# A change to a kernel

A Trainium2 kernel in Tile. Each change is traced through the code before it is run; then its result is given, and at the end why.

## The inputs

From the reference program:

~~~python
D_MODEL = 1024
BATCH = 1
SEQ = 2048
DEPTH = 1
N_MIXERS = 2
HEAD_DIM = 64
MIX_WIDTH = 3 * D_MODEL // 4
MEM_WIDTH = D_MODEL - MIX_WIDTH
MEM_HEADS = 4
MEM_HEAD_DIM = MEM_WIDTH // MEM_HEADS
MEM_TOKENS = 256
RWKV_HEADS = MIX_WIDTH // HEAD_DIM
DECAY_LORA = 64
ICLR_LORA = 64
GATE_LORA = 128
RWKV_COLS = 3 * MIX_WIDTH + DECAY_LORA + ICLR_LORA + GATE_LORA
RWKV_IN = RWKV_COLS + MEM_WIDTH
DIFF_HEADS = MIX_WIDTH // (2 * HEAD_DIM)
DIFF_IN = 3 * MIX_WIDTH + MEM_WIDTH
D_FF = 4 * D_MODEL
N_RWKV_LAYERS = (DEPTH + N_MIXERS - 1) // N_MIXERS
N_DIFF_LAYERS = DEPTH // N_MIXERS
Q_BLOCK = 128
RMS_EPS = 1e-6
GN_EPS = 64e-5
kernel_name = "rwkv7_diffattn_alibi_memxattn_hybrid"
~~~

The reference program's inputs, by name, type and shape:

~~~text
x: float32 [1, 2048, 1024]
mem: float32 [1, 256, 1024]
norm_mix_g: float32 [1, 1024]
norm_ffn_g: float32 [1, 1024]
w_out: float32 [1, 1024, 1024]
w_ff1: float32 [1, 1024, 4096]
w_ff2: float32 [1, 4096, 1024]
mem_norm_g: float32 [1024]
w_mem_kv: float32 [1024, 512]
mem_q_norm_g: float32 [1, 64]
mem_k_norm_g: float32 [1, 64]
rw_in: float32 [1, 1024, 2816]
rw_mu: float32 [1, 2560]
rw_w0: float32 [1, 768]
rw_w2: float32 [1, 64, 768]
rw_a0: float32 [1, 768]
rw_a2: float32 [1, 64, 768]
rw_g2: float32 [1, 128, 768]
rw_k_k: float32 [1, 768]
rw_k_a: float32 [1, 768]
rw_r_k: float32 [1, 12, 64]
rw_lnx_g: float32 [1, 768]
rw_lnx_b: float32 [1, 768]
df_in: float32 [0, 1024, 2560]
df_q_norm_g: float32 [0, 2, 64]
df_k_norm_g: float32 [0, 2, 64]
df_lq1: float32 [0, 64]
df_lk1: float32 [0, 64]
df_lq2: float32 [0, 64]
df_lk2: float32 [0, 64]
df_subln_g: float32 [0, 128]
~~~

## The kernel

This version passes the check below. Parts that the changes do not touch are left out, as marked.

~~~python
import math
from contextlib import ExitStack
import concourse.bass as bass
import concourse.tile as tile
from concourse import mybir
from concourse.masks import make_identity
from concourse._compat import with_exitstack
F32 = mybir.dt.float32
F32R = mybir.dt.float32r
BF16 = mybir.dt.bfloat16
AF = mybir.ActivationFunctionType
ALU = mybir.AluOpType
AX = mybir.AxisListType
TC = dict(schedule_with_timeline_sim=True)
PSUM = bass.MemoryType.PSUM
DRAM = bass.MemoryType.DRAM
P = 128
T = 2048
D = 1024
KB = D // P
NG = 4
G = T // NG
MW = 768
NB = MW // P
NH = 12
HD = 64
MH = 4
MT = 256
DFF = 4096
NPB = 22
C = 64
NPAIR = T // P
WQ = 4
WBUF = 8
SLB = 7
PARTS = (96, 64, 0)
XB = 2
NST = 22
UPX = 3000
UPM = 3000
UPS = 400
LAG = 3
PAIR_RANKS = 640
CUTS = [0, 3.17, 8.01, 11.51, 12.67, 13.54, 14.66, 15.27, 15.84]
SPAN = list(zip(CUTS, CUTS[1:]))
KAPPA = math.exp(-0.5) / 2.0
RMS_EPS = 1e-6
GN_EPS = 64e-5
@with_exitstack
def hybrid_layer(
    ctx: ExitStack,
    tc: tile.TileContext,
    x, mem, g_mix, g_ffn, w_out, w_ff1, w_ff2, g_mem, w_mem_kv, q_g, k_g,
    rw_in, rw_mu, rw_w0, rw_w2, rw_a0, rw_a2, rw_g2, rw_k_k, rw_k_a, rw_r_k,
    rw_lnx_g, rw_lnx_b, out,
):
# ... lines 57 to 60 left out
    dram = ctx.enter_context(tc.tile_pool(name="dram", bufs=1, space=DRAM))
    cst = ctx.enter_context(tc.tile_pool(name="cst", bufs=1))
    ident = cst.tile([P, P], F32, name="ident")
    make_identity(nc, ident)
    nhalf = cst.tile([P, 16], F32, name="nhalf")
    nc.vector.memset(nhalf, -0.5)
    def rsqrt_mean(pool, ssum, n, count, eps, tag):
        t0 = pool.tile([ssum.shape[0], n], F32, tag=tag + "m", name=tag + "m")
        nc.vector.tensor_scalar(t0, ssum, 1.0 / count, eps, ALU.mult, ALU.add)
        t1 = pool.tile([ssum.shape[0], n], F32, tag=tag + "r", name=tag + "r")
        nc.gpsimd.tensor_tensor(t1, t0, nhalf[: ssum.shape[0], :n], op=ALU.pow)
        return t1
    def split(src, hi, lo, gain=None):
        if gain is None:
            nc.scalar.copy(hi, src)
            nc.vector.tensor_tensor(lo, src, hi.bitcast(F32), op=ALU.subtract)
        else:
            nc.scalar.activation(hi, src, AF.Copy, scale=gain)
            nc.vector.scalar_tensor_tensor(lo, src, gain, hi.bitcast(F32), ALU.mult, ALU.subtract)
    def mm3_steps(ps, wh, wl, xh, xl, nk):
        for k in range(nk):
            for i, (a, b) in enumerate(((wh, xh), (wh, xl), (wl, xh))):
                nc.tensor.matmul(ps, a(k), b(k), start=(k == 0 and i == 0), stop=(k == nk - 1 and i == 2))
            yield
    def mm3(*args):
        for _ in mm3_steps(*args):
            pass
    rank = {}
    def dense(first, last, *steps):
        kept = tc.cur_priority
        pos = lambda q: rank["base"] + (q + LAG) * PAIR_RANKS
# ... lines 92 to 101 left out
        tc.cur_priority = kept
    def mixed(a, b, na, nb):
        b, due = iter(b), 0
        for s in a:
            yield s
            due += nb
            if due >= na:
                due -= na
                next(b, None)
        yield from b
    rk_d = [dram.tile([2 * NB, P, G], F32, name=f"rk_d{g}") for g in range(NG)]
    v_d = [dram.tile([G, MW], F32, name=f"v_d{g}") for g in range(NG)]
    lin_d = [dram.tile([2, P, G], F32, name=f"lin_d{g}") for g in range(NG)]
    sg_d = [dram.tile([P, G], F32, name=f"sg_d{g}") for g in range(NG)]
    q_d = [dram.tile([2, P, G], F32, name=f"q_d{g}") for g in range(NG)]
    mem_d = [dram.tile([P, 2, G], F32, name=f"mem_d{g}") for g in range(NG)]
    mix_d = [dram.tile([P, NB, G], F32, name=f"mix_d{g}") for g in range(NG)]
    x2_d = [dram.tile([G, D], F32, name=f"x2_d{g}") for g in range(NG)]
    def rows_norm(pool, src, dst, junk):
        ss = pool.tile([P, 1], F32, tag="nss", name="nss")
        nc.scalar.activation(junk, src, AF.Square, accum_out=ss)
        rstd = rsqrt_mean(pool, ss, 1, D, RMS_EPS, "n")
        nc.vector.tensor_scalar_mul(dst, src, rstd)
    def to_T(ps_pool, tag, src, dst):
        for h in range(2):
            pt = ps_pool.tile([P, 4, P], F32, tag=tag, name="pt")
            for i in range(4):
                k = 4 * h + i
                nc.tensor.transpose(pt[:, i, :], src[:, k * P : (k + 1) * P], ident)
            split(pt, *dst[h])
            yield
    def halves(hi, lo, tsl):
        return [(hi[h][:, :, tsl], lo[h][:, :, tsl]) for h in range(2)]
    def gain_col(pool, src, name):
        t = pool.tile([P, KB], F32, name=name)
        nc.sync.dma_start(t, src.rearrange("(k p) -> p k", p=P))
        return t
    psx = ctx.enter_context(tc.tile_pool(name="psx", bufs=3, space=PSUM))
    bstk = ctx.enter_context(ExitStack())
    cb = bstk.enter_context(tc.tile_pool(name="b_c", bufs=1))
    ld = bstk.enter_context(tc.tile_pool(name="b_ld", bufs=1))
    pr = bstk.enter_context(tc.tile_pool(name="b_pr", bufs=1))
    ck = bstk.enter_context(tc.tile_pool(name="b_ck", bufs=4))
    mx = bstk.enter_context(tc.tile_pool(name="b_mx", bufs=1))
    st = bstk.enter_context(tc.tile_pool(name="b_st", bufs=3))
    psa = bstk.enter_context(tc.tile_pool(name="b_pa", bufs=2, space=PSUM))
    psc = bstk.enter_context(tc.tile_pool(name="b_pc", bufs=1, space=PSUM))
    psz = bstk.enter_context(tc.tile_pool(name="b_pz", bufs=1, space=PSUM))
    psy = bstk.enter_context(tc.tile_pool(name="b_py", bufs=1, space=PSUM))
    def col(src, name):
        t = cb.tile([P, NB], F32, name=name)
        nc.sync.dma_start(t, src.rearrange("(b p) -> p b", p=P))
        return t
    flat = lambda a: a.rearrange("p b t -> p (b t)")
    chunked = lambda a: a.rearrange("p b (c t) -> p b c t", c=2)
    heads = lambda a: a.rearrange("p (h d) -> p h d", d=HD)
    bycol = lambda a: a.rearrange("p (b two d) -> p two b d", two=2, d=HD)
    bc = lambda a: a.unsqueeze(2).to_broadcast([a.shape[0], a.shape[1], HD])
    K = {}
    def scan_setup():
# ... lines 162 to 164 left out
        K["ka2"] = ka2 = cb.tile([P, NB], F32, name="ka2")
        nc.vector.tensor_scalar_mul(ka2, kac, 0.5)
        K["ka1"] = ka1 = cb.tile([P, NB], F32, name="ka1")
        nc.vector.tensor_scalar(ka1, kac, -0.5, 1.0, ALU.mult, ALU.add)
        K["lgr"] = lgr = cb.tile([P, MW], F32, name="lgr")
        nc.sync.dma_start(lgr, rw_lnx_g.to_broadcast([P, MW]))
        K["lora"], K["lob"] = [], []
        for which, (w2, w0) in enumerate(((rw_w2, rw_w0), (rw_a2, rw_a0))):
            src = pr.tile([P, MW], F32, tag="kk", name="lsrc")
            for o in range(2):
                nc.sync.dma_start(src[o * HD : (o + 1) * HD], w2[0])
            wt = cb.tile([P, MW], F32R, name=f"lora{which}")
            lo = pr.tile([P, MW], F32R, tag="EM", name="llo")
# ... lines 178 to 184 left out
        K["sel2"] = sel2 = cb.tile([96 + NH, MW], BF16, name="sel2")
# ... lines 186 to 193 left out
        K["rn3"] = rn3 = cb.tile([96 + NH, P], BF16, name="rn3")
        nc.gpsimd.memset(rn3, 0.0)
        K["g2s"] = g2s = cb.tile([P, MW], F32, name="g2s")
        nc.sync.dma_start(g2s, rw_g2[0])
        K["rkm"] = rkm = cb.tile([P, NB, 2], F32, name="rkm")
# ... lines 199 to 202 left out
        K["sel1"] = sel1 = cb.tile([P, NB * NH], F32, name="sel1")
# ... lines 204 to 206 left out
        K["msk"] = msk = cb.tile([P, P], F32, name="msk")
# ... lines 208 to 213 left out
        K["rst"] = rst = cb.tile([P, 2 * P], F32, name="rst")
        nc.vector.memset(rst, 1.0)
        nc.vector.memset(rst.rearrange("p (a c) -> p a c", c=C)[:, :, 0], 0.0)
        zrow = K["zrow"] = dram.tile([2, 512], F32, name="zrow")
        ztmp = pr.tile([1, 512], F32, tag="zt", name="ztmp")
# ... lines 219 to 222 left out
        K["E"] = cb.tile([P, NB, 2, C + 1], F32, name="E")
        K["Z"] = [cb.tile([P, NB, 2 * C], F32, name=f"Z{i}") for i in range(3)]
        K["te2"] = [cb.tile([P, NB, 32], F32, name=f"te2{i}") for i in range(2)]
# ... lines 226 to 228 left out
        S = st.tile([P, NB, HD], F32, tag="S", name="S")
        nc.vector.memset(S, 0.0)
        return S
    def head(h):
        return (h % 2) * NB + h // 2
    def prepare(p):
        tc.cur_priority -= UPS
        g, t0 = p // 4, (p % 4) * P
        tsl = slice(t0, t0 + P)
        R = ld.tile([P, NB, P], F32, name="R")
        nc.sync.dma_start(R, rk_d[g][:NB, :, tsl].rearrange("b p t -> p b t"))
        KT = ld.tile([P, NB, P], F32, name="KT")
        nc.sync.dma_start(KT, rk_d[g][NB:, :, tsl].rearrange("b p t -> p b t"))
        if p % 2 == 0:
            L = ld.tile([P, 2, 2, 2 * P], F32R, name="lin")
# ... lines 244 to 247 left out
        pss = psa.tile([96 + NH, P], F32, tag="a", name="pss")[96:]
        for b in range(NB):
            sq = pr.tile([P, P], F32, tag="sq", name="sq", bufs=2)
# ... lines 251 to 253 left out
        rn2 = pr.tile([96 + NH, P], F32, name="rn2")[96:]
# ... lines 255 to 257 left out
        mid = pr.tile([96 + NH, P], BF16, name="mid")[96:]
# ... lines 259 to 263 left out
        if p % 2 == 0:
            K["th"] = []
            for which in range(2):
                t = pr.tile([P, 2, NB, P], F32, name=f"th{which}")
                for b in range(NB):
                    if b % 2 == 0:
                        pz = psa.tile([P, 2, 2 * P], F32, tag="a", name="pl")
# ... lines 271 to 281 left out
        E = K["E"]
        nc.scalar.activation(E[:, :, :, 1:], chunked(cs), AF.Exp, scale=-KAPPA)
        EM = pr.tile([P, NB, P], F32, name="EM")
        nc.scalar.activation(EM, cs, AF.Exp, scale=KAPPA)
        kk = pr.tile([P, NB, P], F32, name="kk")
# ... lines 287 to 289 left out
        BK = []
        for c in range(2):
            BK.append(pr.tile([P, NB, 2 * C], F32, tag="BK", name="BK", bufs=2))
            ch[c]["WV"] = wv = ck.tile([P, MW], F32, name="WV", bufs=3)
# ... lines 294 to 297 left out
        for hb in range(2):
            pn = psa.tile([P, 3, P], F32, tag="a", name="pn")
# ... lines 300 to 315 left out
        for c in range(2):
            d = ch[c]
            cc = slice(c * C, c * C + C)
            d["AR"] = AR = ck.tile([P, NB, 2 * C], F32, name="AR", bufs=4)
            nc.vector.tensor_tensor(AR[:, :, :C], kk[:, :, cc], E[:, :, c, :C], op=ALU.mult)
            nc.vector.tensor_tensor(AR[:, :, C:], R[:, :, cc], E[:, :, c, 1:], op=ALU.mult)
            d["ec"] = ec = ck.tile([P, NB], F32, name="ec")
            nc.scalar.copy(ec, E[:, :, c, C])
        nd = dram.tile([2, 2, NH, 32, 32], F32, tag="nd", name="nd", bufs=3)
        for c in range(2):
            d = ch[c]
            d["PT"] = PT = ck.tile([P, NH, 2 * C], F32, name="PT", bufs=4)
            for hb in range(2):
                pps = [psa.tile([P, 3, 2 * C], F32, tag="a", name="pp") for _ in range(2)]
# ... lines 330 to 344 left out
        psb = psz.tile([P, NH], F32, tag="z", name="psb")
# ... lines 346 to 350 left out
        bs = pr.tile([P, NH], F32, name="bs", bufs=2)
        nc.scalar.copy(bs, psb)
        tc.cur_priority += UPS
        Ti = pr.tile([96, 32, 32], F32, name="Ti")
        for par in range(2):
            nc.sync.dma_start(Ti[48 * par : 48 * par + 48], nd.rearrange("b c i s t -> (b c i) s t"))
        for c in range(2):
            ch[c]["BKT"] = BKT = ck.tile([P, MW], F32, name="BKT", bufs=3)
            for q in range(2):
                pb = psz.tile([P, 3, P], F32, tag="z", name="pb")
# ... lines 361 to 363 left out
        Zw = pr.tile([96, 16, 32], F32, name="Zw")
# ... lines 365 to 367 left out
        zt = pr.tile([96, 16, 32], F32, name="zt")
# ... lines 369 to 378 left out
        zdr = dram.tile([2, 2, NH, 32, 32], F32, tag="zdr", name="zdr", bufs=3)
# ... lines 380 to 383 left out
        for c in range(2):
# ... lines 385 to 390 left out
            te = pr.tile([32, NH, 32], F32, name="te")
# ... lines 392 to 395 left out
            pe = psz.tile([P, NB, 32], F32, tag="z", name="pe")
# ... lines 397 to 402 left out
            pe = psz.tile([P, NB, 32], F32, tag="z", name="pe2")
# ... lines 404 to 411 left out
    def scan(d, S):
        states = []
        for c in range(2):
            e = d["ch"][c]
            AR, PT, WV, Z, BKT = (e[n] for n in ("AR", "PT", "WV", "Z", "BKT"))
# ... lines 417 to 419 left out
            rhs = pr.tile([P, NB, HD], F32, tag="rhs", name="rhs")
            pc = psc.tile([P, NB, HD], F32, tag="c", name="prhs")
# ... lines 422 to 426 left out
            pc = psc.tile([P, NB, HD], F32, tag="c", name="pw")
# ... lines 428 to 433 left out
            pS = psc.tile([P, NB, HD], F32, tag="c", name="pS")
# ... lines 435 to 438 left out
            Sn = st.tile([P, NB, HD], F32, tag="S", name="S")
            nc.vector.tensor_tensor(Sn, S, pS, op=ALU.add)
            nc.vector.tensor_tensor(Sn, Sn, bc(e["ec"]), op=ALU.mult)
            S = Sn
        return S, states
    def post(p, d, states):
        g, t0 = p // 4, (p % 4) * P
        SG = ld.tile([P, P], F32, name="SG")
        nc.sync.dma_start(SG, sg_d[g][:, t0 : t0 + P])
        Vn = ld.tile([P, MW], F32, name="Vn")
        nc.sync.dma_start(Vn, v_d[g][t0 : t0 + P, :])
        yc = mx.tile([P, NH, HD], F32, name="yc")
        yq = yc.rearrange("p (b two) d -> p two b d", two=2)
        for q in range(2):
            py = psy.tile([P, NB, HD], F32, tag="y", name=f"py{q}")
# ... lines 454 to 466 left out
        bst = mx.tile([P, NH, 6], F32, name="bst")
        for h in range(NH):
            nc.vector.bn_stats(bst[:, h, :], yc[:, h, :])
        mean, dm, var = (mx.tile([P, NH], F32, name=n) for n in ("mean", "dm", "var"))
        nc.vector.tensor_tensor(mean, bst[:, :, 1], bst[:, :, 4], op=ALU.add)
        nc.vector.tensor_tensor(dm, bst[:, :, 1], bst[:, :, 4], op=ALU.subtract)
        nc.vector.tensor_tensor(var, bst[:, :, 2], bst[:, :, 5], op=ALU.add)
        nc.vector.scalar_tensor_tensor(dm, dm, HD / 4.0, dm, ALU.mult, ALU.mult)
        nc.vector.tensor_tensor(var, var, dm, op=ALU.add)
        rstd = rsqrt_mean(mx, var, NH, HD, GN_EPS, "y")
        nc.vector.scalar_tensor_tensor(mean, mean, -0.5, rstd, ALU.mult, ALU.mult)
        nc.gpsimd.tensor_tensor(yc, yc, bc(rstd), op=ALU.mult)
        nc.gpsimd.tensor_tensor(yc, yc, bc(mean), op=ALU.add)
        nc.gpsimd.tensor_tensor(yc, yc, heads(K["lgr"]), op=ALU.mult)
        bonus = heads(Vn)
        nc.gpsimd.tensor_tensor(bonus, bonus, bc(d["bs"]), op=ALU.mult)
        nc.gpsimd.tensor_tensor(yc, yc, bonus, op=ALU.add)
        yf = yc.rearrange("p h d -> p (h d)")
        mixT = mx.tile([P, NB, P], F32, name="mixT")
        for q in range(2):
            bsl = slice(3 * q, 3 * q + 3)
            pt = psy.tile([P, 3, P], F32, tag="y", name="pty")
            for i in range(3):
                b = 3 * q + i
                nc.tensor.transpose(pt[:, i, :], yf[:, b * P : (b + 1) * P], ident)
            for i in range(3):
                b = 3 * q + i
                nc.scalar.activation(mixT[:, b, :], pt[:, i, :], AF.Identity, bias=K["lbc"][:, b : b + 1])
            pg = psy.tile([P, 3, P], F32, tag="y", name="pg")
            for i in range(3):
                b = 3 * q + i
                nc.tensor.matmul(pg[:, i, :], K["g2s"][:, b * P : (b + 1) * P], SG,
                                 start=True, stop=True)
            nc.vector.tensor_tensor(mixT[:, bsl, :], mixT[:, bsl, :], pg, op=ALU.mult)
        nc.sync.dma_start(mix_d[g][:, :, t0 : t0 + P], mixT)
    astk = ctx.enter_context(ExitStack())
    xp = astk.enter_context(tc.tile_pool(name="a_x", bufs=1))
    wp = astk.enter_context(tc.tile_pool(name="a_w", bufs=WBUF))
    ep = astk.enter_context(tc.tile_pool(name="a_e", bufs=2))
    gmc = gain_col(cst, g_mix[0], "gmc")
    gfc = gain_col(cst, g_ffn[0], "gfc")
    gm = gain_col(cst, g_mem, "gm")
    muc = xp.tile([P, 20], F32, name="muc")
    nc.sync.dma_start(muc, rw_mu[0].rearrange("(b p) -> p b", p=P))
    omc = xp.tile([P, 20], F32, name="omc")
    nc.vector.tensor_scalar(omc, muc, -1.0, 1.0, ALU.mult, ALU.add)
    last = [xp.tile([P, 20], F32, name=f"last{i}") for i in range(2)]
    w_d = [dram.tile([P, WQ, 2, KB // WQ, P], F32, name=f"w_d{b}") for b in range(NPB)]
    def small(shape, name, dt=F32):
        return ep.tile(shape, dt, tag="sl", name=name, bufs=SLB)
    def weights():
        n = KB // WQ
        w = [wp.tile([P, 2, n, P], F32R, tag="w", name="w") for _ in range(WQ)]
        return w, lambda k: w[k // n][:, 0, k % n, :], lambda k: w[k // n][:, 1, k % n, :]
    def operands(name):
        return [xp.tile([P, 4, G], F32R, tag=name, name=name, bufs=2) for _ in range(2)]
    def xrows(name):
        return xp.tile([P, D], F32, tag="xt", name=name, bufs=XB)
    def load_w(w, src, copy=None, idle=False):
        n = KB // WQ
        for i, t in enumerate(w):
            ws = (ck.tile([P, n, P], F32, tag=("AR", "BKT", "WV")[i % 3], name="ws", bufs=(4, 3, 3)[i % 3]) if idle
                  else small([P, n, P], "ws"))
            nc.sync.dma_start(ws, src[i * n * P : (i + 1) * n * P, :].rearrange("(k p) c -> p k c", p=P))
            for j in range(n):
                k = i * n + j
                split(ws[:, j], t[:, 0, j], t[:, 1, j], gmc[:, k : k + 1])
            if copy is not None:
                nc.sync.dma_start(copy[:, i], t.bitcast(F32))
    def weights256(src, gain=None):
        w = []
        for k2 in range(KB // 2):
            ws = small([P, 2, 256], "ws")
            nc.sync.dma_start(ws, src[2 * k2 * P : (2 * k2 + 2) * P, :].rearrange("(k p) n -> p k n", p=P))
            for k in range(2):
                w.append(wp.tile([P, 2, 256], F32R, tag="w", name="wo"))
                kk = 2 * k2 + k
                split(ws[:, k], w[-1][:, 0], w[-1][:, 1], None if gain is None else gain[:, kk : kk + 1])
        return w
    def rows_mm(po, th, tl, w):
        for k in range(KB):
            for t in range(2):
                for i, (a, b) in enumerate(((th, 0), (th, 1), (tl, 0))):
                    nc.tensor.matmul(po[:, t, :], a(k, t), w[k][:, b],
                                     start=(k == 0 and i == 0 and t == 0),
                                     stop=(k == KB - 1 and i == 2 and t == 1))
            yield
    def project(g):
        xh, xl = operands("xh"), operands("xl")
        for tt in range(4):
            tc.cur_priority -= UPX
            xt = ck.tile([P, D], F32, tag="PT", name="xt", bufs=4) if g == 0 else xrows("xt")
            r0 = g * G + tt * P
            nc.sync.dma_start(xt, x[r0 : r0 + P, :])
            rows_norm(xp, xt, xt, xp.tile([P, D], BF16, name="junk"))
# ... lines 562 to 568 left out
        for b in range(NPB):
# ... lines 570 to 575 left out
            pz = psx.tile([P, G], F32, tag="x", name="pz")
# ... lines 577 to 585 left out
    def shift_store(g, b, pz):
        sl = small([P, G], "sl")
        if b >= 20:
            nc.scalar.copy(sl, pz)
            nc.sync.dma_start(q_d[g][b - 20], sl)
            return None
        mu = muc[:, b : b + 1]
        nc.scalar.activation(sl, pz, AF.Copy, scale=omc[:, b : b + 1])
        nc.vector.scalar_tensor_tensor(sl[:, 1:], pz[:, : G - 1], mu, sl[:, 1:], ALU.mult, ALU.add)
        if g > 0:
            nc.vector.scalar_tensor_tensor(
                sl[:, 0:1], last[(g + 1) % 2][:, b : b + 1], mu, sl[:, 0:1], ALU.mult, ALU.add)
        if g < NG - 1:
            nc.vector.tensor_copy(last[g % 2][:, b : b + 1], pz[:, G - 1 : G])
        if b < 12:
            nc.sync.dma_start(rk_d[g][b], sl)
        elif b < 18:
            def rows():
                pt = psx.tile([P, 4, P], F32, tag="x", name="pv")
                for tt in range(4):
                    nc.tensor.transpose(pt[:, tt, :], sl[:, tt * P : (tt + 1) * P], ident)
                vt = small([P, 4, P], "vt")
                nc.scalar.copy(vt, pt)
                c0 = (b - 12) * P
                nc.sync.dma_start(v_d[g][:, c0 : c0 + P].rearrange("(t p) c -> p t c", p=P), vt)
            return rows
        elif b == 18:
            nc.scalar.activation(sl[:HD, :], sl[:HD, :], AF.Tanh)
            hi, lo = small([P, G], "lih", F32R), small([P, G], "lil", F32R)
            split(sl, hi, lo)
            nc.sync.dma_start(lin_d[g][0], hi.bitcast(F32))
            nc.sync.dma_start(lin_d[g][1], lo.bitcast(F32))
        else:
            nc.scalar.activation(sl, sl, AF.Tanh, scale=0.5)
            nc.vector.tensor_scalar(sl, sl, 0.5, 0.5, ALU.mult, ALU.add)
            nc.sync.dma_start(sg_d[g], sl)
        return None
    kTm = cst.tile([P, 2, MT], F32, name="kTm")
    vm = cst.tile([P, 2, MH * HD], F32, name="vm")
    sel3 = cst.tile([P, 2], F32, name="sel3")
    def memory_setup():
        nc.vector.memset(sel3, 0.0)
        nc.vector.memset(sel3[:HD, 0:1], 1.0)
        nc.vector.memset(sel3[HD:, 1:2], 1.0)
        qk = small([P, 3, HD], "qk")
        nc.sync.dma_start(qk[:, 0, :], q_g.to_broadcast([P, HD]))
        nc.sync.dma_start(qk[:, 1, :], k_g.to_broadcast([P, HD]))
        gqk = qk[:, 2, :]
        nc.vector.scalar_tensor_tensor(gqk, qk[:, 0, :], HD**-0.5, qk[:, 1, :], ALU.mult, ALU.mult)
        mh = [ck.tile([P, 4, MT], F32R, tag="PT", name="mh", bufs=4) for _ in range(2)]
        ml = [ck.tile([P, 4, MT], F32R, tag="PT", name="ml", bufs=4) for _ in range(2)]
        for mb in range(2):
            mt = xrows("mt")
            nc.sync.dma_start(mt, mem[mb * P : (mb + 1) * P, :])
            rows_norm(xp, mt, mt, xp.tile([P, D], BF16, name="junk"))
            msl = slice(mb * P, (mb + 1) * P)
            yield from to_T(psx, "x", mt, [(mh[h][:, :, msl], ml[h][:, :, msl]) for h in range(2)])
        for part in range(2):
            w = weights256(w_mem_kv[:, part * 256 : part * 256 + 256], gm)
            pk = psx.tile([P, 2, 256], F32, tag="x", name="pk")
            yield from rows_mm(pk, lambda k, mb: mh[k // 4][:, k % 4, mb * P : (mb + 1) * P],
                               lambda k, mb: ml[k // 4][:, k % 4, mb * P : (mb + 1) * P], w)
            if part == 1:
                nc.scalar.copy(vm, pk)
                break
            kraw = small([P, 2 * MH, HD], "kraw")
            ksq = small([P, 2 * MH, HD], "ksq")
            nc.scalar.copy(kraw.rearrange("p h d -> p (h d)"), pk.rearrange("p m c -> p (m c)"))
            nc.scalar.activation(ksq, kraw, AF.Square)
            kss = xp.tile([P, 2 * MH], F32, name="kss")
            nc.vector.tensor_reduce(kss, ksq, axis=AX.X, op=ALU.add)
            krs = rsqrt_mean(xp, kss, 2 * MH, HD, RMS_EPS, "k")
            nc.vector.tensor_tensor(kraw, kraw, bc(krs), op=ALU.mult)
            nc.vector.tensor_tensor(kraw, kraw, gqk.unsqueeze(1).to_broadcast([P, 2 * MH, HD]), op=ALU.mult)
            pkt = psx.tile([P, 2, MT], F32, tag="x", name="pkt")
            for i in range(4):
                nc.tensor.transpose(pkt[:, i % 2, (i // 2) * P : (i // 2 + 1) * P],
                                    kraw[:, 2 * i : 2 * i + 2, :].rearrange("p h d -> p (h d)"), ident)
            nc.scalar.copy(kTm, pkt)
            yield
    def mem_attention(g, t0):
# ... lines 667 to 670 left out
        pq = psx.tile([P, MH], F32, tag="x", name="pq")
# ... lines 672 to 677 left out
        mxs = xp.tile([P, MH], F32, name="mxs")
        den = xp.tile([P, MH], F32, name="den")
        rden = xp.tile([P, MH], F32, name="rden")
        pes = []
        pzs = [psx.tile([P, 2, MT], F32, tag="x", name="psco") for _ in range(2)]
# ... lines 683 to 686 left out
        for hh in range(2):
# ... lines 688 to 701 left out
        for hh in range(2):
            pp = psx.tile([P, 2, 2, P], F32, tag="x", name="ppt")
# ... lines 704 to 710 left out
        po = psx.tile([P, 2, P], F32, tag="x", name="po")
# ... lines 712 to 719 left out
    def output(g, parts=(0, 1)):
# ... lines 721 to 733 left out
        for qq in range(4):
            csl = slice(qq * 256, (qq + 1) * 256)
            w = weights256(w_out[0][:, csl])
            for t2 in parts:
# ... lines 738 to 741 left out
                po = psx.tile([P, 2, 256], F32, tag="x", name="pout")
                yield from rows_mm(po, lambda k, t: mh[k // 4][:, k % 4, r0 + t * P : r0 + (t + 1) * P],
                                   lambda k, t: ml[k // 4][:, k % 4, r0 + t * P : r0 + (t + 1) * P], w)
                nc.vector.tensor_tensor(xr, xr, po, op=ALU.add)
                nc.sync.dma_start(x2_d[g][r0 : r0 + 256, csl].rearrange("(t p) c -> p t c", p=P), xr)
    def memory(*groups):
        for g in groups:
            for tt in range(4):
                yield from mem_attention(g, tt * P)
    for _ in mixed(project(0), memory_setup(), 184, 21):
        pass
    S = scan_setup()
    rank["base"] = tc.cur_priority
    nxt = prepare(0)
    dense(*SPAN[0], (project(1), 184))
    dense(*SPAN[1], (mixed(project(2), memory(0), 184, 24), 208))
    dense(*SPAN[2], (mixed(project(3), memory(1, 2), 184, 48), 232))
    for p in range(NPAIR):
        d = nxt
        S, states = scan(d, S)
        if p + 1 < NPAIR:
            nxt = prepare(p + 1)
        post(p, d, states)
        if p == 3:
            dense(*SPAN[3], (mixed(output(0), memory(3), 64, 24), 88))
        elif p in (7, 11):
            dense(*SPAN[p // 4 + 3], (output(p // 4), 64))
        elif p in (13, 15):
            dense(*SPAN[p // 2], (output(3, (p // 2 % 2,)), 32))
    tc.cur_priority = rank["base"] + 20 * PAIR_RANKS
    astk.close()
    bstk.close()
    tp = ctx.enter_context(tc.tile_pool(name="c_t", bufs=2, reuse_waits="tile"))
    xs = ctx.enter_context(tc.tile_pool(name="c_x", bufs=2, reuse_waits="tile"))
    wp2 = ctx.enter_context(tc.tile_pool(name="c_w", bufs=2, reuse_waits="tile"))
    hp = ctx.enter_context(tc.tile_pool(name="c_h", bufs=4, reuse_waits="tile"))
    ac = ctx.enter_context(tc.tile_pool(name="c_acc", bufs=9, reuse_waits="tile"))
    psu = ctx.enter_context(tc.tile_pool(name="c_ps", bufs=2, space=PSUM, reuse_waits="tile"))
    pso = ctx.enter_context(tc.tile_pool(name="c_py", bufs=3, space=PSUM, reuse_waits="tile"))
    def load_split(src, k, n, gain=None):
        s = wp2.tile([P, k * n], F32, tag="ws", name="ws")
        v = lambda t: t.rearrange("p (k n) -> p k n", k=k)
        nc.sync.dma_start(v(s), src.rearrange("(k p) n -> p k n", p=P))
        h = wp2.tile([P, k * n], F32R, tag="wh", name="wh")
        l = wp2.tile([P, k * n], F32R, tag="wl", name="wl")
        if gain is None:
            split(s, h, l)
        else:
            for i in range(k):
                split(v(s)[:, i], v(h)[:, i], v(l)[:, i], gain[:, i : i + 1])
        return v(h), v(l)
    def prologue(hf, ps_pool, tag):
        x2h = [xs.tile([P, KB, G], F32R, tag="x2h", name="x2h") for g in range(2)]
        x2l = [xs.tile([P, KB, G], F32R, tag="x2l", name="x2l") for g in range(2)]
        for i in range(8):
            t0 = (i % 4) * P
            xn = tp.tile([P, D], F32, tag="xn", name="xn", bufs=3)
            nc.sync.dma_start(xn, x2_d[2 * hf + i // 4][t0 : t0 + P, :])
            rows_norm(tp, xn, xn, tp.tile([P, D], BF16, name="junk"))
            for _ in to_T(ps_pool, tag, xn, [(x2h[i // 4][:, 4 * h : 4 * h + 4, t0 : t0 + P],
                                              x2l[i // 4][:, 4 * h : 4 * h + 4, t0 : t0 + P]) for h in range(2)]):
                pass
        return x2h, x2l
    tc.cur_priority = rank["base"] + 16 * PAIR_RANKS
    x2h, x2l = prologue(0, pso, "py")
    tc.cur_priority = rank["base"] + 20 * PAIR_RANKS
    for hf in range(2):
        acc = []
        for i in range(8):
            a = ac.tile([P, D], F32, tag="acc", name="acc")
            t0 = (i % 4) * P
            nc.sync.dma_start(a, x2_d[2 * hf + i // 4][t0 : t0 + P, :])
            acc.append(a)
        for fc in range(8):
            hh, hl = [], []
            for f2 in range(2):
                c0 = fc * 512 + f2 * 256
                wh, wl = load_split(w_ff1[0][:, c0 : c0 + 256], KB, 256, gfc)
                for b in range(2):
                    th = hp.tile([P, 2 * G], F32R, tag="hh", name="hh")
                    tl = hp.tile([P, 2 * G], F32R, tag="hl", name="hl")
                    for g in range(2):
                        pu = psu.tile([P, G], F32, tag="pu", name="pu")
                        mm3(pu, lambda k: wh[:, k, b * P : (b + 1) * P],
                            lambda k: wl[:, k, b * P : (b + 1) * P],
                            lambda k: x2h[g][:, k, :], lambda k: x2l[g][:, k, :], KB)
                        u = tp.tile([P, G], F32, tag="u", name="u")
                        nc.scalar.activation(u, pu, AF.Relu)
                        nc.vector.tensor_tensor(u, u, u, op=ALU.mult)
                        split(u, th[:, g * G : (g + 1) * G], tl[:, g * G : (g + 1) * G])
                    hh.append(th)
                    hl.append(tl)
            if hf == 0 and fc == 7:
                nxt = prologue(1, psx, "x")
            for n in range(2):
                wh, wl = load_split(
                    w_ff2[0][fc * 512 : (fc + 1) * 512, n * 512 : (n + 1) * 512], 4, 512)
                for i in range(8):
                    py = pso.tile([P, 512], F32, tag="py", name="py")
                    tsl = slice(i * P, (i + 1) * P)
                    mm3(py, lambda k: hh[k][:, tsl], lambda k: hl[k][:, tsl],
                        lambda k: wh[:, k, :], lambda k: wl[:, k, :], 4)
                    a = acc[i][:, n * 512 : (n + 1) * 512]
                    nc.vector.tensor_tensor(a, a, py, op=ALU.add)
        for i in range(8):
            r0 = hf * 1024 + i * P
            nc.sync.dma_start(out[r0 : r0 + P, :], acc[i])
        x2h, x2l = nxt
_INS = ["x", "mem", "norm_mix_g", "norm_ffn_g", "w_out", "w_ff1", "w_ff2", "mem_norm_g", "w_mem_kv",
        "mem_q_norm_g", "mem_k_norm_g", "rw_in", "rw_mu", "rw_w0", "rw_w2", "rw_a0", "rw_a2", "rw_g2",
        "rw_k_k", "rw_k_a", "rw_r_k", "rw_lnx_g", "rw_lnx_b"]
_OUTS = [((1, 2048, 1024), "float32")]
def kernel(**inputs):
# ... lines 855 to 858 left out
    from concourse.bass_utils import run_bass_kernel_spmd as _run
    nc = _bacc.Bacc("TRN2", target_bir_lowering=False, num_devices=1, dynamic_dma_scratch_size=1024)
    arrays, args = {}, []
    for name in _INS:
        a = _np.ascontiguousarray(inputs[name])
        arrays[f"in_{name}_dram"] = a
        args.append(nc.dram_tensor(f"in_{name}_dram", a.shape, _mybir.dt.from_np(a.dtype), kind="ExternalInput").ap())
    for i, (shape, dtype) in enumerate(_OUTS):
        dt = _mybir.dt.from_np(_np.dtype(dtype))
        args.append(nc.dram_tensor(f"out_{i}_dram", shape, dt, kind="ExternalOutput").ap())
    with _tile.TileContext(nc, **TC) as tc:
        hybrid_layer(tc, *args)
    r = _run(nc, [arrays], core_ids=[0])
    return r.results[0]["out_0_dram"]
~~~

## The check

Each version is built for the chip and then run in the instruction-level simulator with its race detector on. The run must end, and the outputs must be finite and agree with the reference within bounds. A version can fail by a data race, a semaphore race, a deadlock, NaN or inf, wrong values, a read of memory that it has not written, or a refusal by the build. The simulator fills memory that was never written with NaN and refuses most reads of bytes that still belong to an earlier tile. Tile gives a tile its slot at its first write; tiles of one tag take their slots in the order in which the code first writes them, while other ready work may be reordered; a deadlock over slots is found when the kernel is built.

## Change 1, to the kernel above

~~~diff
--- before.py
+++ after.py
@@ -46,6 +46,7 @@
 KAPPA = math.exp(-0.5) / 2.0
 RMS_EPS = 1e-6
 GN_EPS = 64e-5
+FBUF = 19
 @with_exitstack
 def hybrid_layer(
     ctx: ExitStack,
@@ -136,7 +137,8 @@
         t = pool.tile([P, KB], F32, name=name)
         nc.sync.dma_start(t, src.rearrange("(k p) -> p k", p=P))
         return t
-    psx = ctx.enter_context(tc.tile_pool(name="psx", bufs=3, space=PSUM))
+    xstk = ctx.enter_context(ExitStack())
+    psx = xstk.enter_context(tc.tile_pool(name="psx", bufs=3, space=PSUM))
     bstk = ctx.enter_context(ExitStack())
     cb = bstk.enter_context(tc.tile_pool(name="b_c", bufs=1))
     ld = bstk.enter_context(tc.tile_pool(name="b_ld", bufs=1))
@@ -503,9 +505,8 @@
     xp = astk.enter_context(tc.tile_pool(name="a_x", bufs=1))
     wp = astk.enter_context(tc.tile_pool(name="a_w", bufs=WBUF))
     ep = astk.enter_context(tc.tile_pool(name="a_e", bufs=2))
-    gmc = gain_col(cst, g_mix[0], "gmc")
-    gfc = gain_col(cst, g_ffn[0], "gfc")
-    gm = gain_col(cst, g_mem, "gm")
+    gmc = gain_col(xp, g_mix[0], "gmc")
+    gm = gain_col(xp, g_mem, "gm")
     muc = xp.tile([P, 20], F32, name="muc")
     nc.sync.dma_start(muc, rw_mu[0].rearrange("(b p) -> p b", p=P))
     omc = xp.tile([P, 20], F32, name="omc")
@@ -620,9 +621,9 @@
             nc.vector.tensor_scalar(sl, sl, 0.5, 0.5, ALU.mult, ALU.add)
             nc.sync.dma_start(sg_d[g], sl)
         return None
-    kTm = cst.tile([P, 2, MT], F32, name="kTm")
-    vm = cst.tile([P, 2, MH * HD], F32, name="vm")
-    sel3 = cst.tile([P, 2], F32, name="sel3")
+    kTm = xp.tile([P, 2, MT], F32, name="kTm")
+    vm = xp.tile([P, 2, MH * HD], F32, name="vm")
+    sel3 = xp.tile([P, 2], F32, name="sel3")
     def memory_setup():
         nc.vector.memset(sel3, 0.0)
         nc.vector.memset(sel3[:HD, 0:1], 1.0)
@@ -771,82 +772,202 @@
     tc.cur_priority = rank["base"] + 20 * PAIR_RANKS
     astk.close()
     bstk.close()
+    xstk.close()
+    NCH = DFF // 256
+    xs = ctx.enter_context(tc.tile_pool(name="c_x", bufs=1, reuse_waits="tile"))
     tp = ctx.enter_context(tc.tile_pool(name="c_t", bufs=2, reuse_waits="tile"))
-    xs = ctx.enter_context(tc.tile_pool(name="c_x", bufs=2, reuse_waits="tile"))
-    wp2 = ctx.enter_context(tc.tile_pool(name="c_w", bufs=2, reuse_waits="tile"))
-    hp = ctx.enter_context(tc.tile_pool(name="c_h", bufs=4, reuse_waits="tile"))
-    ac = ctx.enter_context(tc.tile_pool(name="c_acc", bufs=9, reuse_waits="tile"))
-    psu = ctx.enter_context(tc.tile_pool(name="c_ps", bufs=2, space=PSUM, reuse_waits="tile"))
-    pso = ctx.enter_context(tc.tile_pool(name="c_py", bufs=3, space=PSUM, reuse_waits="tile"))
-    def load_split(src, k, n, gain=None):
-        s = wp2.tile([P, k * n], F32, tag="ws", name="ws")
-        v = lambda t: t.rearrange("p (k n) -> p k n", k=k)
-        nc.sync.dma_start(v(s), src.rearrange("(k p) n -> p k n", p=P))
-        h = wp2.tile([P, k * n], F32R, tag="wh", name="wh")
-        l = wp2.tile([P, k * n], F32R, tag="wl", name="wl")
-        if gain is None:
-            split(s, h, l)
-        else:
-            for i in range(k):
-                split(v(s)[:, i], v(h)[:, i], v(l)[:, i], gain[:, i : i + 1])
-        return v(h), v(l)
-    def prologue(hf, ps_pool, tag):
-        x2h = [xs.tile([P, KB, G], F32R, tag="x2h", name="x2h") for g in range(2)]
-        x2l = [xs.tile([P, KB, G], F32R, tag="x2l", name="x2l") for g in range(2)]
-        for i in range(8):
-            t0 = (i % 4) * P
-            xn = tp.tile([P, D], F32, tag="xn", name="xn", bufs=3)
-            nc.sync.dma_start(xn, x2_d[2 * hf + i // 4][t0 : t0 + P, :])
-            rows_norm(tp, xn, xn, tp.tile([P, D], BF16, name="junk"))
-            for _ in to_T(ps_pool, tag, xn, [(x2h[i // 4][:, 4 * h : 4 * h + 4, t0 : t0 + P],
-                                              x2l[i // 4][:, 4 * h : 4 * h + 4, t0 : t0 + P]) for h in range(2)]):
-                pass
-        return x2h, x2l
+    wq = ctx.enter_context(tc.tile_pool(name="c_w", bufs=3, reuse_waits="tile"))
+    rp = ctx.enter_context(tc.tile_pool(name="c_r", bufs=16, reuse_waits="tile"))
+    fp = ctx.enter_context(tc.tile_pool(name="c_f", bufs=FBUF, reuse_waits="tile"))
+    pso = ctx.enter_context(tc.tile_pool(name="c_ps", bufs=1, space=PSUM, reuse_waits="tile"))
+    hc_d = [[dram.tile([7, P, G], F32, name=f"hc_d{hf}_{c}") for c in range(NCH)] for hf in range(2)]
+    t2_d = [dram.tile([4, P, 512], F32, name=f"t2_d{c}") for c in range(NCH)]
+    def bank(i, shape, name):
+        return pso.tile(shape, F32, tag=f"b{i}", name=name)
+    def ft(name):
+        return fp.tile([P, 512], F32, tag="f", name=name)
+    def parts(src, name):
+        h = rp.tile([P, 512], F32R, tag="r", name=name + "h")
+        l = rp.tile([P, 512], F32R, tag="r", name=name + "l")
+        split(src, h, l)
+        return h, l
+    def add(o, a, b):
+        nc.gpsimd.tensor_tensor(o, a, b, op=ALU.add)
+    def sub(o, a, b):
+        nc.gpsimd.tensor_tensor(o, a, b, op=ALU.subtract)
+    gfr = xs.tile([P, D], F32, name="gfr")
+    def prologue(hf, banks):
+        B = {n: [xs.tile([P, 4, G], F32R, name=f"x{n}{p}") for p in "hl"]
+             for n in ("11", "21", "22", "T1", "T3", "T2", "T4")}
+        if hf == 0:
+            nc.sync.dma_start(gfr, g_ffn.to_broadcast([P, D]))
+        nb = 0
+        for i in range(4):
+            tsl = slice(i * P, (i + 1) * P)
+            raw = {}
+            for l in range(2):
+                xn = tp.tile([P, D], F32, tag="xn", name="xn")
+                nc.sync.dma_start(xn, x2_d[2 * hf + l][tsl, :])
+                ss = tp.tile([P, 1], F32, tag="nss", name="nss")
+                nc.scalar.activation(tp.tile([P, D], BF16, name="junk", bufs=1), xn, AF.Square, accum_out=ss)
+                rstd = rsqrt_mean(tp, ss, 1, D, RMS_EPS, "n")
+                nc.vector.scalar_tensor_tensor(xn, xn, rstd, gfr, ALU.mult, ALU.mult)
+                for j in range(2):
+                    pt = bank(banks[nb % len(banks)], [P, 4, P], "pt")
+                    nb += 1
+                    for k in range(4):
+                        nc.tensor.transpose(pt[:, k, :], xn[:, (4 * j + k) * P : (4 * j + k + 1) * P], ident)
+                    raw[j, l] = ft("xraw").rearrange("p (k t) -> p k t", k=4)
+                    nc.scalar.copy(raw[j, l], pt)
+                    yield
+            put = lambda n, src: split(src, B[n][0][:, :, tsl], B[n][1][:, :, tsl])
+            b11, b12, b21, b22 = raw[0, 0], raw[0, 1], raw[1, 0], raw[1, 1]
+            put("11", b11)
+            put("21", b21)
+            put("22", b22)
+            sub(b11, b12, b11)
+            put("T1", b11)
+            sub(b12, b22, b12)
+            put("T3", b12)
+            sub(b22, b22, b11)
+            put("T2", b22)
+            sub(b21, b21, b22)
+            put("T4", b21)
+            yield
+        yield B
+    def product(ps, a, b, first):
+        for k in range(4):
+            for i, (u, v) in enumerate(((0, 0), (0, 1), (1, 0))):
+                nc.tensor.matmul(ps, a[u][:, k * P : (k + 1) * P], b[v][:, k, :],
+                                 start=(first and k == 0 and i == 0), stop=(k == 3 and i == 2))
+    def layer1(hf, B):
+        for c in range(NCH):
+            ws = wq.tile([P, KB, 256], F32, tag="w", name="ws")
+            nc.sync.dma_start(ws, w_ff1[0][:, c * 256 : (c + 1) * 256].rearrange("(k p) n -> p k n", p=P))
+            A = lambda i, j: ws[:, 4 * j : 4 * j + 4, i * P : (i + 1) * P]
+            v = lambda t: t.rearrange("p (k n) -> p k n", k=4)
+            S1, S2, S3, S4 = (v(ft(f"ws{i}")) for i in range(4))
+            add(S1, A(1, 0), A(1, 1))
+            sub(S2, S1, A(0, 0))
+            sub(S3, A(0, 0), A(1, 0))
+            sub(S4, A(0, 1), S2)
+            def w(src, name):
+                h = rp.tile([P, 512], F32R, tag="r", name=name + "h")
+                l = rp.tile([P, 512], F32R, tag="r", name=name + "l")
+                split(src, v(h), v(l))
+                return h, l
+            if hf == 0:
+                wt = wq.tile([P, 2, D], F32, tag="w", name="wt")
+                nc.sync.dma_start(
+                    wt, w_ff2[0][c * 256 : (c + 1) * 256, :].rearrange("(j p) n -> p j n", p=P))
+                b11, b12, b21, b22 = (wt[:, j, n * 512 : (n + 1) * 512] for j in range(2) for n in range(2))
+                T1, T2, T3, T4 = (ft(f"wt{i}") for i in range(4))
+                sub(T1, b12, b11)
+                sub(T2, b22, T1)
+                sub(T3, b22, b12)
+                sub(T4, b21, T2)
+                for i, t in enumerate((T1, T2, T3, T4)):
+                    nc.sync.dma_start(t2_d[c][i], t)
+            q = 4 * ((c + 1) % 2)
+            pa, pb, pc, pd = (bank(q + i, [P, G], "pu") for i in range(4))
+            product(pa, w(A(0, 0), "a11"), B["11"], True)
+            u1 = ft("u1")
+            nc.scalar.copy(u1, pa)
+            product(pb, w(S2, "s2"), B["T2"], True)
+            nc.vector.tensor_tensor(u1, u1, pb, op=ALU.add)
+            product(pc, w(S3, "s3"), B["T3"], True)
+            u3 = ft("u3")
+            nc.vector.tensor_tensor(u3, u1, pc, op=ALU.add)
+            product(pd, w(S1, "s1"), B["T1"], True)
+            nc.vector.tensor_tensor(u3, u3, pd, op=ALU.add)
+            product(pa, w(A(0, 1), "a12"), B["21"], False)
+            h11 = ft("h11")
+            nc.scalar.activation(h11, pa, AF.Relu)
+            product(pc, w(A(1, 1), "a22"), B["T4"], False)
+            h12 = ft("h12")
+            nc.vector.tensor_tensor(h12, u1, pc, op=ALU.add)
+            product(pd, w(S4, "s4"), B["22"], False)
+            nc.vector.tensor_tensor(u1, u1, pd, op=ALU.add)
+            nc.vector.tensor_tensor(h11, h11, h11, op=ALU.mult)
+            for t in (u3, h12, u1):
+                nc.vector.scalar_tensor_tensor(t, t, 0.0, t, ALU.max, ALU.mult)
+            a11, a12, a21, a22 = h11, h12, u1, u3
+            s1, s2, s3, s4 = (ft(f"hs{i}") for i in range(4))
+            add(s1, a21, a22)
+            sub(s2, s1, a11)
+            sub(s3, a11, a21)
+            sub(s4, a12, s2)
+            for i, t in enumerate((a11, s2, a12, s3, s1, a22, s4)):
+                nc.sync.dma_start(hc_d[hf][c][i], t)
+    def layer2(hf, aside):
+        w2 = lambda c, j, n: w_ff2[0][c * 256 + j * P : c * 256 + (j + 1) * P, n * 512 : (n + 1) * 512]
+        x2q = lambda l, m, n: x2_d[2 * hf + l][m * P : (m + 1) * P, n * 512 : (n + 1) * 512]
+        X, Y = range(4), range(4, 8)
+        plan = ((X, True, lambda c: w2(c, 0, 0)),
+                (Y, True, lambda c: t2_d[c][1]),
+                (X, False, lambda c: w2(c, 1, 0)),
+                (Y, True, lambda c: t2_d[c][2]),
+                (X, True, lambda c: t2_d[c][0]),
+                (Y, False, lambda c: t2_d[c][3]),
+                (X, False, lambda c: w2(c, 1, 1)))
+        u1 = u3 = None
+        ps = {}
+        def store(l, m, n, base, p):
+            xr = ft("xr")
+            nc.sync.dma_start(xr, x2q(l, m, n))
+            if base is not None:
+                add(xr, xr, base)
+            nc.vector.tensor_tensor(xr, xr, p, op=ALU.add)
+            r0 = (2 * hf + l) * G + m * P
+            nc.sync.dma_start(out[r0 : r0 + P, n * 512 : (n + 1) * 512], xr)
+        for i, (banks, fresh, wsrc) in enumerate(plan):
+            for c in range(NCH):
+                hr, wr = ft("hr"), ft("wr")
+                nc.sync.dma_start(hr, hc_d[hf][c][i])
+                nc.sync.dma_start(wr, wsrc(c))
+                a, b = parts(hr, "hh"), parts(wr, "wp")
+                if c == 0 and fresh:
+                    for m, bk in enumerate(banks):
+                        ps[bk] = bank(bk, [P, 512], "py")
+                for m, bk in enumerate(banks):
+                    for t, (u, v) in enumerate(((0, 0), (0, 1), (1, 0))):
+                        nc.tensor.matmul(ps[bk], a[u][:, m * P : (m + 1) * P], b[v],
+                                         start=(fresh and c == 0 and t == 0), stop=(c == NCH - 1 and t == 2))
+                if i in (2, 3) and c >= 4:
+                    next(aside, None)
+            q = [ps[bk] for bk in banks]
+            for m in range(4):
+                if i == 0:
+                    u1 = (u1 or []) + [ft("y1")]
+                    nc.scalar.copy(u1[m], q[m])
+                elif i == 1:
+                    nc.vector.tensor_tensor(u1[m], u1[m], q[m], op=ALU.add)
+                elif i == 2:
+                    store(0, m, 0, None, q[m])
+                elif i == 3:
+                    u3 = (u3 or []) + [ft("y3")]
+                    nc.vector.tensor_tensor(u3[m], u1[m], q[m], op=ALU.add)
+                elif i == 4:
+                    store(1, m, 1, u3[m], q[m])
+                elif i == 5:
+                    store(1, m, 0, u1[m], q[m])
+                else:
+                    store(0, m, 1, u1[m], q[m])
     tc.cur_priority = rank["base"] + 16 * PAIR_RANKS
-    x2h, x2l = prologue(0, pso, "py")
+    B = list(prologue(0, (3, 4, 6)))[-1]
     tc.cur_priority = rank["base"] + 20 * PAIR_RANKS
-    for hf in range(2):
-        acc = []
-        for i in range(8):
-            a = ac.tile([P, D], F32, tag="acc", name="acc")
-            t0 = (i % 4) * P
-            nc.sync.dma_start(a, x2_d[2 * hf + i // 4][t0 : t0 + P, :])
-            acc.append(a)
-        for fc in range(8):
-            hh, hl = [], []
-            for f2 in range(2):
-                c0 = fc * 512 + f2 * 256
-                wh, wl = load_split(w_ff1[0][:, c0 : c0 + 256], KB, 256, gfc)
-                for b in range(2):
-                    th = hp.tile([P, 2 * G], F32R, tag="hh", name="hh")
-                    tl = hp.tile([P, 2 * G], F32R, tag="hl", name="hl")
-                    for g in range(2):
-                        pu = psu.tile([P, G], F32, tag="pu", name="pu")
-                        mm3(pu, lambda k: wh[:, k, b * P : (b + 1) * P],
-                            lambda k: wl[:, k, b * P : (b + 1) * P],
-                            lambda k: x2h[g][:, k, :], lambda k: x2l[g][:, k, :], KB)
-                        u = tp.tile([P, G], F32, tag="u", name="u")
-                        nc.scalar.activation(u, pu, AF.Relu)
-                        nc.vector.tensor_tensor(u, u, u, op=ALU.mult)
-                        split(u, th[:, g * G : (g + 1) * G], tl[:, g * G : (g + 1) * G])
-                    hh.append(th)
-                    hl.append(tl)
-            if hf == 0 and fc == 7:
-                nxt = prologue(1, psx, "x")
-            for n in range(2):
-                wh, wl = load_split(
-                    w_ff2[0][fc * 512 : (fc + 1) * 512, n * 512 : (n + 1) * 512], 4, 512)
-                for i in range(8):
-                    py = pso.tile([P, 512], F32, tag="py", name="py")
-                    tsl = slice(i * P, (i + 1) * P)
-                    mm3(py, lambda k: hh[k][:, tsl], lambda k: hl[k][:, tsl],
-                        lambda k: wh[:, k, :], lambda k: wl[:, k, :], 4)
-                    a = acc[i][:, n * 512 : (n + 1) * 512]
-                    nc.vector.tensor_tensor(a, a, py, op=ALU.add)
-        for i in range(8):
-            r0 = hf * 1024 + i * P
-            nc.sync.dma_start(out[r0 : r0 + P, :], acc[i])
-        x2h, x2l = nxt
+    layer1(0, B)
+    got = []
+    def aside():
+        for b in prologue(1, (4, 5, 6, 7, 4, 5, 6, 7, 0, 1, 2, 3, 0, 1, 2, 3)):
+            got.append(b)
+            yield
+    rest = aside()
+    layer2(0, rest)
+    for _ in rest:
+        pass
+    layer1(1, got[-1])
+    layer2(1, iter(()))
 _INS = ["x", "mem", "norm_mix_g", "norm_ffn_g", "w_out", "w_ff1", "w_ff2", "mem_norm_g", "w_mem_kv",
         "mem_q_norm_g", "mem_k_norm_g", "rw_in", "rw_mu", "rw_w0", "rw_w2", "rw_a0", "rw_a2", "rw_g2",
         "rw_k_k", "rw_k_a", "rw_r_k", "rw_lnx_g", "rw_lnx_b"]
~~~

### Trace

1. The diff, hunk by hunk.
- `FBUF = 19`: slot count of pool `c_f`.
- `psx` moves into its own stack `xstk` (3 PSUM banks).
- `gmc`, `gm` move from `cst` to `xp`; `gfc` is removed.
- `kTm`, `vm`, `sel3` move from `cst` to `xp`.
- `xstk.close()` follows `bstk.close()`. Pools of the tail: `c_x` (bufs 1), `c_t` (2), `c_w` (3), `c_r` (16), `c_f` (19), `c_ps` (PSUM tags `b0` to `b7`, one slot each). New DRAM tiles `hc_d`, `t2_d`. New tile `gfr`. `prologue` becomes a generator; `product`, `layer1` and `layer2` compute both layers as seven-product 2×2 block multiplies. The second prologue is stepped inside `layer2(0, rest)`.

2. Are the moved tiles read after `astk.close()`? `gmc` is read in `load_w`, `gm` and `kTm`, `vm`, `sel3` belong to the memory code, and all those calls stand above the close. The printed tail reads only `ident` and `nhalf`, still in `cst`. No printed line names `gfc` any more. Parts of `project`, `mem_attention` and `output` are left out. The stacks close in reverse order of opening, freeing all eight banks for `b0` to `b7`.

3. SBUF per partition in the tail, in bytes.
- `cst`: 512 + 64 = 576.
- `c_x`: 14 × 8192 + 4096 = 118784.
- `c_t`: `xn` 8192, `junk` 2048, three small tags × 2 × 32 = 192; 10432.
- `c_w`: 3 × 8192 = 24576.
- `c_r`: 16 × 2048 = 32768.
- `c_f`: 19 × 2048 = 38912.

The total is 226048. The Trainium skill, page "SBUF — State Buffer", gives 224 KiB active, 229376 bytes; `dynamic_dma_scratch_size=1024` leaves about 228,200. The margin is about 2,100 bytes, and unseen lines 57 to 60 could reduce it. On the printed lines it fits.

4. `gfr`: `nc.sync.dma_start(gfr, g_ffn.to_broadcast([P, D]))` at `hf == 0` comes before the first `scalar_tensor_tensor`; `hf == 1` reads the same tile. Each `pt` is 2 KiB, filled by four transposes, then copied to `raw[j, l]`. GpSimd `sub` touches only SBUF tiles over all 128 partitions, each core on its own rows.

5. Prologue algebra. `b11` becomes T1 = B12 − B11, `b12` becomes T3 = B22 − B12, `b22` becomes T2 = B22 − T1, `b21` becomes B21 − T2. Each `put` of an original block is written before its overwrite, and Tile tracks that hazard.

6. `layer1` algebra, with P1 = A11·B11, P6 = S2·T2, P7 = S3·T3, P5 = S1·T1. `u1` = P1 + P6; `u3` = `u1` + P7 + P5 = C22. `pa` gains A12·B21: C11. `pc` = P7 + A22·(B21 − T2), so `h12` = C21. `pd` = P5 + S4·B22, so the final `u1` = C12. With tokens as rows for layer 2, block (l, j) is C(j, l): a12 = C21 = `h12`, a21 = C12 = `u1`, as assigned. `(t max 0) * t` equals relu squared.

7. Accumulation with `start=False` after a read: the Trainium skill, page "PSUM — Partial Sum Buffer", says the last flag changes nothing on the chip and a synchronised read within a group is allowed. Each tile owns its bank, and the matmul with `start=True` wrote all 512 columns, so the bits are set. Whether the builder accepts a continued group after `stop=True` is not shown.

8. `layer2` algebra. `hc_d` order a11, s2, a12, s3, s1, a22, s4 meets w11, T2, w21, T3, T1, T4, w22. i=2 stores C11 at (0, 0). i=4 stores `u3` + P5 at (1, 1). i=5 stores `u1` + P7 + a22·T4 at (1, 0). i=6 stores `u1` + P5 + s4·w22 at (0, 1). All four quadrants are right, and `t2_d` is written in `layer1(0)` before any read.

9. Do the aside steps collide with live PSUM tiles? One `prologue` trip i yields 4 times for transposes and once for the puts: 20 yields, then `yield B`, 21 in all. `next(aside, None)` runs for c = 4 to 15: 12 calls in plan step 2, 12 in step 3.

The bank list changes after 8 transposes, that is after yield 10 (trips 0 and 1). Calls in step 2:
- calls 1 to 4 (c = 4 to 7): `b4` to `b7`; call 5: puts.
- calls 6 to 9: `b4` to `b7`; call 10 (c = 13): puts.
- call 11 (c = 14): `nb` = 8, `banks[8]` = 0, tag `b0`.
- call 12 (c = 15): `nb` = 9, tag `b1`.

The Y tiles of step 1 are last read by the `u1` adds before step 2, so calls 1 to 9 find `b4` to `b7` releasable. Calls 11 and 12 fall still inside step 2.

10. Who holds `b0` at call 11? `ps[0]`, allocated at step 0. Step 2 is `(X, False, ...)` and accumulates on it. Its remaining accesses are the matmuls of c = 15 and `store(0, m, 0, None, q[m])`, both written after the new `pt`. The tag has one slot, so the transposes into `pt` wait for the release of `ps[0]`. That is a cycle only if the later matmuls or the store depend on `pt`, since Tile may move ready work ahead of a blocked transpose.

11. Is there such a dependence? After the blocked transposes comes `nc.scalar.copy(raw[j, l], pt)`, the first write of `xraw`, a tile of tag `"f"`. The next trip, c = 15, opens with `hr, wr = ft("hr"), ft("wr")`, also tag `"f"`, first written by their DMAs. Tiles of one tag are first written in code order, so the `hr` load comes after the `xraw` copy. The chain is:
- release of `ps[0]` needs the c = 15 matmuls and the store;
- those matmuls need `parts(hr, "hh")` and so the `hr` DMA;
- that DMA follows the first write of `xraw`;
- that copy reads `pt`, which needs the slot of `b0`.

The chain closes on itself. `xr` in `store` is also tag `"f"` and sits behind the same `xraw`, a second edge of the cycle. The 19 slots do not help, since order blocks it and not count.

12. The rest. Calls 13 to 21 come in step 3, using `b2`, `b3`, then `b0` to `b3`, after the stores of step 2 are written; these would be sound. The `B` tags of the second prologue wait only on `layer1(0)`. Live `"f"` tiles in `layer2` peak near 4 + 4 + 4 + 3 = 15, below 19. In `layer1`, tag `"w"` has three slots for `ws` and `wt`, and `wt` frees after its four subtractions.

13. Weighing. The algebra holds and the space fits narrowly. The slot cycle of steps 9 to 11 follows from counts in printed lines and holds on every schedule; such a cycle is found at the build. A refusal for space or for the continued groups is possible but not shown. The forecast is a deadlock over tag `b0`.

Verdict before the run: it deadlocks (chance of passing: 7 in 100).

### Result

The version deadlocked.

~~~text
DeadlockException: Deadlock detected!
Tile ws_24517 (needed by I-24518, InstDMACopy from kernel.py::846) is waiting for a slot of tag 'w' of pool 'c_w' (bufs=3); all of that tag's slots are held by ws_24049, ws_24205, ws_24361.
Tile xn_22567 (needed by I-22568, InstDMACopy from kernel.py::810) is waiting for a slot of tag 'xn' (without tag= or offset=, a tile's tag is its name) of pool 'c_t' (bufs=2); all of that tag's slots are held by xn_22265, xn_22453.
Tile pt_22275 (needed by I-22276, InstMatmult from kernel.py::819) is waiting for a slot of tag 'b0' of pool 'c_ps' (bufs=1); all of that tag's slots are held by py_20983.
Tile pt_22306 (needed by I-22307, InstMatmult from kernel.py::819) is waiting for a slot of tag 'b1' of pool 'c_ps' (bufs=1); all of that tag's slots are held by py_20984.
Tile pt_22463 (needed by I-22464, InstMatmult from kernel.py::819) is waiting for a slot of tag 'b2' of pool 'c_ps' (bufs=1); all of that tag's slots are held by py_20985.
Tile pt_22494 (needed by I-22495, InstMatmult from kernel.py::819) is waiting for a slot of tag 'b3' of pool 'c_ps' (bufs=1); all of that tag's slots are held by py_20986.
If the tiles on a line above must be live at the same time, raise bufs= for their tag or give some of them another tag.
  line 990, in kernel: with _tile.TileContext(nc, **TC) as tc:
~~~

## Trying a fix

Steps 9 to 11 found this: `pt_22275` and `pt_22306` are calls 11 and 12, waiting for `b0` and `b1`, held by `py_20983` and `py_20984`. The `b2`, `b3`, `xn` and `ws` lines queue behind. Transposes 9 and 10 need Y banks, idle until step 3.

~~~diff
--- before.py
+++ after.py
@@ -960,5 +960,5 @@
     got = []
     def aside():
-        for b in prologue(1, (4, 5, 6, 7, 4, 5, 6, 7, 0, 1, 2, 3, 0, 1, 2, 3)):
+        for b in prologue(1, (4, 5, 6, 7, 4, 5, 6, 7, 4, 5, 0, 1, 2, 3, 0, 1)):
             got.append(b)
             yield
~~~

All ten transposes of plan step 2 now use `b4` to `b7`, before step 3 takes them. The last six use `b0` to `b3` in step 3, after the stores and before step 4. Slot counts and SBUF space are unchanged. The failed run reached scheduling of the tail, so the space probably fits. The continued PSUM groups and the rounding of the seven-product form remain untested; they are the main risk. Chance of passing: 87 in 100.

The patched version stopped with an error in the simulator.

~~~text
RuntimeError: I-18353: start=False matmul into pu_18275 outside an open accumulation group in that PSUM bank (none started, already stopped, or the data belongs to another group): missing start=True?
~~~

### A second try, on top of the first

The first fault is gone: the build now schedules, and another fault it hid shows. `pu_18275` is a tile of `layer1`. `product` sets `stop` at k == 3 and i == 2 whatever `first` is, so `pa`, `pc` and `pd` end their groups before `product(..., False)` adds with `start=False`; the message names that. Step 7 left it open. `layer2` does likewise: plan entries 2, 5 and 6 continue banks stopped at c == 15 in 0, 3 and 4. This repair keeps each product in a legal group. Holding groups open would leave the partial reads inside them, whose acceptance is not shown. Each product therefore opens its own group, and the earlier sums stay in SBUF: P1 in `h11` and `y0`, u1 + P7 in `h12` and `u3`, and P5 in `u1`.

~~~diff
--- before.py
+++ after.py
@@ -872,23 +872,23 @@
             pa, pb, pc, pd = (bank(q + i, [P, G], "pu") for i in range(4))
             product(pa, w(A(0, 0), "a11"), B["11"], True)
+            h11 = ft("h11")
+            nc.scalar.copy(h11, pa)
+            product(pb, w(S2, "s2"), B["T2"], True)
             u1 = ft("u1")
-            nc.scalar.copy(u1, pa)
-            product(pb, w(S2, "s2"), B["T2"], True)
-            nc.vector.tensor_tensor(u1, u1, pb, op=ALU.add)
+            nc.vector.tensor_tensor(u1, h11, pb, op=ALU.add)
             product(pc, w(S3, "s3"), B["T3"], True)
-            u3 = ft("u3")
-            nc.vector.tensor_tensor(u3, u1, pc, op=ALU.add)
-            product(pd, w(S1, "s1"), B["T1"], True)
-            nc.vector.tensor_tensor(u3, u3, pd, op=ALU.add)
-            product(pa, w(A(0, 1), "a12"), B["21"], False)
-            h11 = ft("h11")
-            nc.scalar.activation(h11, pa, AF.Relu)
-            product(pc, w(A(1, 1), "a22"), B["T4"], False)
             h12 = ft("h12")
             nc.vector.tensor_tensor(h12, u1, pc, op=ALU.add)
-            product(pd, w(S4, "s4"), B["22"], False)
+            product(pd, w(S1, "s1"), B["T1"], True)
+            u3 = ft("u3")
+            nc.vector.tensor_tensor(u3, h12, pd, op=ALU.add)
             nc.vector.tensor_tensor(u1, u1, pd, op=ALU.add)
-            nc.vector.tensor_tensor(h11, h11, h11, op=ALU.mult)
-            for t in (u3, h12, u1):
+            product(pa, w(A(0, 1), "a12"), B["21"], True)
+            nc.vector.tensor_tensor(h11, h11, pa, op=ALU.add)
+            product(pc, w(A(1, 1), "a22"), B["T4"], True)
+            nc.vector.tensor_tensor(h12, h12, pc, op=ALU.add)
+            product(pd, w(S4, "s4"), B["22"], True)
+            nc.vector.tensor_tensor(u1, u1, pd, op=ALU.add)
+            for t in (h11, u3, h12, u1):
                 nc.vector.scalar_tensor_tensor(t, t, 0.0, t, ALU.max, ALU.mult)
             a11, a12, a21, a22 = h11, h12, u1, u3
@@ -906,10 +906,10 @@
         plan = ((X, True, lambda c: w2(c, 0, 0)),
                 (Y, True, lambda c: t2_d[c][1]),
-                (X, False, lambda c: w2(c, 1, 0)),
+                (X, True, lambda c: w2(c, 1, 0)),
                 (Y, True, lambda c: t2_d[c][2]),
                 (X, True, lambda c: t2_d[c][0]),
-                (Y, False, lambda c: t2_d[c][3]),
-                (X, False, lambda c: w2(c, 1, 1)))
-        u1 = u3 = None
+                (Y, True, lambda c: t2_d[c][3]),
+                (X, True, lambda c: w2(c, 1, 1)))
+        y0 = u1 = u3 = None
         ps = {}
         def store(l, m, n, base, p):
@@ -939,10 +939,11 @@
             for m in range(4):
                 if i == 0:
+                    y0 = (y0 or []) + [ft("y0")]
+                    nc.scalar.copy(y0[m], q[m])
+                elif i == 1:
                     u1 = (u1 or []) + [ft("y1")]
-                    nc.scalar.copy(u1[m], q[m])
-                elif i == 1:
-                    nc.vector.tensor_tensor(u1[m], u1[m], q[m], op=ALU.add)
+                    nc.vector.tensor_tensor(u1[m], y0[m], q[m], op=ALU.add)
                 elif i == 2:
-                    store(0, m, 0, None, q[m])
+                    store(0, m, 0, y0[m], q[m])
                 elif i == 3:
                     u3 = (u3 or []) + [ft("y3")]
@@ -950,6 +951,7 @@
                 elif i == 4:
                     store(1, m, 1, u3[m], q[m])
+                    nc.vector.tensor_tensor(u1[m], u1[m], q[m], op=ALU.add)
                 elif i == 5:
-                    store(1, m, 0, u1[m], q[m])
+                    store(1, m, 0, u3[m], q[m])
                 else:
                     store(0, m, 1, u1[m], q[m])
~~~

No printed matmul of the tail now continues a stopped group. The quadrants keep their sums: C21 and (1, 0) take u1 + P7, C12 and (0, 1) take u1 + P5. In `layer2` tag `f` peaks near 15 tiles in plan step 2, with `y0`, `y1`, `xraw`, `hr`, `wr` and `xr`, below 19. SBUF space is unchanged. The remaining risk is the accuracy of the seven-product sums or a fault later in the tail. Chance of passing: 88 in 100.

The patched version passed the check.

The runs confirm both causes, and the patched version passed; it was not run on a chip. The bank list cures the deadlock. The four hunks of the second try ran only together, so none is proven alone; they give up adding second products inside PSUM, for more adds on tiles in SBUF. "Tag `f` peaks near 15" is over: no `xr` is live beside four `xraw`, so code order gives 14. The printed tail shows no further place to mend.

## Why change 1 failed

Tile's rule decides the deadlock: tiles of one tag are first written in code order. The closing edge, tag `"f"`, is likely; the message does not name it. Before the change, `prologue(1, psx, "x")` took its transposes from another pool than `py`, so none waited on an accumulator.

The second rule is the simulator's: a matmul with `start=False`, as this kernel writes it, needs an open group in its bank, and `stop` ends the group. The old `mm3` put every sum into one group and read it only after the stop. On the chip the last flag changes nothing, as step 7 says, so only the checker objects, and the patch cures this fault for the check.

On a chip. The build stops while the instructions are being ordered, so no program exists and nothing reaches a chip.

The trace in hindsight. Steps 9 to 11 decided the first result; the `"f"` edge of step 11 remains inferred.

Step 12 overcounts with "4 + 4 + 4 + 3 = 15": the `xraw` tiles end at call 20 (step 3, c = 11), before `u3` exists, and no `xr` is live beside four `xraw`, so code order gives at most 10.

Steps 2 and 3 rested partly on left-out lines; the patched version keeps those pools, which settles space and the moved tiles for the check. Step 7's doubt was justified: the continued groups are refused, by the simulator and not by the builder, once the deadlock is gone.

To carry over. When a generator that takes tiles of a tag with few slots is stepped from inside a loop that holds tiles of that tag, count its yields against the loop's calls and map each call to its tag. No call may need a slot that comes free only after accesses which themselves wait for that call's work. Check as well that each matmul with `start=False` finds its group still open.
